# A change to a kernel

A Trainium2 kernel in raw Bass. Each change is traced through the code before it is run; then its result is given, and at the end why.

## The inputs

From the reference program:

~~~python
D_MODEL = 1024
BATCH = 1
SEQ = 1024
DEPTH = 2
DEC_BATCH = 8
DEC_SEQ = 4
PAST_LEN = 256
PAGE_SIZE = 128
N_META = 16
N_A_LAYERS = DEPTH // 2
N_B_LAYERS = DEPTH - N_A_LAYERS
CONV_WIDTH = 3
N_HEADS = 16
HEAD_DIM = D_MODEL // N_HEADS
ATTN_DIM = N_HEADS * HEAD_DIM
D_FF = 4 * D_MODEL
Q_BLOCK = 128
RMS_EPS = 1e-6
FORGET_BIAS = 3.0
NEG_INF = -1e30
kernel_name = "yoco_shortconv_fox_decoder_step"
_drawn_inputs = setup_inputs
def setup_inputs(seed: int = 0) -> dict:
    key = jax.random.key(seed)
    ks = jax.random.split(key, 26)
    f32 = jnp.float32
    n_pages = PAST_LEN // PAGE_SIZE
    n_used = DEC_BATCH * n_pages
    n_pool = (5 * n_used + 3) // 4
    def nrm(k, shape, scale):
        return scale * jax.random.normal(k, shape, f32)
    return {
        "x_prompt": nrm(ks[0], (BATCH, SEQ, D_MODEL), 1.0),
        "x_sample": nrm(ks[1], (DEC_BATCH, DEC_SEQ, D_MODEL), 1.0),
        "cache_k": nrm(ks[2], (n_pool, PAGE_SIZE, N_HEADS, HEAD_DIM), 1.0),
        "cache_v": nrm(ks[3], (n_pool, PAGE_SIZE, N_HEADS, HEAD_DIM), 1.0),
        "cache_logf": jax.nn.log_sigmoid(FORGET_BIAS + nrm(ks[4], (n_pool, PAGE_SIZE, N_HEADS), 1.0)),
        "state_conv": nrm(ks[5], (N_A_LAYERS, DEC_BATCH, CONV_WIDTH - 1, D_MODEL), 1.0),
        "page_table": jax.random.permutation(ks[6], n_pool)[:n_used].reshape(DEC_BATCH, n_pages).astype(jnp.int32),
        "meta_tokens": nrm(ks[7], (N_META, D_MODEL), 1.0),
        "norm_mix": 1.0 + nrm(ks[8], (DEPTH, D_MODEL), 0.02),
        "norm_mlp": 1.0 + nrm(ks[9], (DEPTH, D_MODEL), 0.02),
        "conv_w_in": nrm(ks[10], (N_A_LAYERS, D_MODEL, 3 * D_MODEL), D_MODEL ** -0.5),
        "conv_w": nrm(ks[11], (N_A_LAYERS, CONV_WIDTH, D_MODEL), CONV_WIDTH ** -0.5),
        "conv_w_out": nrm(ks[12], (N_A_LAYERS, D_MODEL, D_MODEL), D_MODEL ** -0.5),
        "norm_kv": 1.0 + nrm(ks[13], (D_MODEL,), 0.02),
        "w_kv": nrm(ks[14], (D_MODEL, 2 * ATTN_DIM), D_MODEL ** -0.5),
        "k_norm": 1.0 + nrm(ks[15], (HEAD_DIM,), 0.02),
        "w_f": nrm(ks[16], (D_MODEL, N_HEADS), 0.5 * D_MODEL ** -0.5),
        "b_f": FORGET_BIAS + nrm(ks[17], (N_HEADS,), 0.1),
        "w_q": nrm(ks[18], (N_B_LAYERS, D_MODEL, ATTN_DIM), D_MODEL ** -0.5),
        "q_norm": 1.0 + nrm(ks[19], (N_B_LAYERS, HEAD_DIM), 0.02),
        "w_o": nrm(ks[20], (N_B_LAYERS, ATTN_DIM, D_MODEL), ATTN_DIM ** -0.5),
        "mlp_w1": nrm(ks[21], (DEPTH, D_MODEL, D_FF), D_MODEL ** -0.5),
        "mlp_w2": nrm(ks[22], (DEPTH, D_FF, D_MODEL), D_FF ** -0.5),
    }
def setup_inputs(seed=0):
    import zlib
    import numpy as np
    out = dict(_drawn_inputs(seed))
    spreads = {}
    factors = {'norm_mlp': 2.736, 'norm_kv': 2.733, 'k_norm': 8.193, 'q_norm': 8.0, 'cache_logf': 16.632}
    for name, (base, spread) in spreads.items():
        noise = np.random.default_rng([zlib.crc32(name.encode()), seed]).standard_normal(out[name].shape)
        drawn = base * np.exp(spread * noise) if base else spread * noise
        out[name] = __import__('jax').numpy.asarray(drawn.astype(out[name].dtype))
    for name, factor in factors.items():
        out[name] = (out[name] * factor).astype(out[name].dtype)
    return out
~~~

## The kernel

This version passes the check below. Parts that the changes do not touch are left out, as marked.

~~~python
from contextlib import ExitStack
import numpy as np
import concourse.bass as bass
from concourse import mybir
F32 = mybir.dt.float32
F32R = mybir.dt.float32r
I32 = mybir.dt.int32
ALU = mybir.AluOpType
ACT = mybir.ActivationFunctionType
P = 128
D = 1024
KC = D // P
# ... lines 13 to 15 left out
DB, DQ = 8, 4
NS = DB * DQ
TOK = NPR + NS
# ... lines 19 to 21 left out
NH, HD = 16, 64
PAST, PAGE = 256, 128
NPAGE = PAST // PAGE
# ... lines 25 to 115 left out
HEADS = NH
# ... lines 117 to 155 left out
KEYS = PAST + NS
D_TURN, D_ROWS, D_OUT = 4, 5, 6
SLOT = 7
TURN_AT = [{0: 0, 2: 1, 4: 2, 5: 3}] + [{0: 0, 2: 1, 4: 2}] * (DB - 1)
def trunk(nc, a, out):
    ctx = ExitStack()
    with ctx:
        at = [nc.sbuf_base + (-nc.sbuf_base) % 32]
        def place(name, shape, dt=F32, offset=None):
# ... lines 165 to 170 left out
        ACC, _ = place("acc", [P, KC, T])
        hid0 = at[0]
        HH, hid1 = place("hid_hi", [P, KC, T], F32R)
        HL, _ = place("hid_lo", [P, KC, T], F32R)
# ... lines 175 to 181 left out
        KSS, o = place("k_sample_t", [P, KC, NS], offset=o)
# ... lines 183 to 188 left out
        assert staged <= o - 4 * KC * NS
        QS, _ = place("q_all", [P, KC, T], offset=hid1)
        IN, _ = place("tokens_in", [P, NT, D], offset=hid0)
# ... lines 192 to 194 left out
        WL, _ = place("w_lo", [P, 2, KC, P], F32R)
        IDR, _ = place("ident", [P, P], F32R)
# ... lines 197 to 199 left out
        MASK, _ = place("mask", [P, P], F32R, offset=ones0)
# ... lines 201 to 205 left out
        LF, _ = place("gate_logits", [NH, T])
        CST, cst1 = place("conv_states", [P, KC, DB * (CW - 1)], offset=lf0)
        UL, _ = place("conv_last", [P, KC, (DB + 1) * (CW - 1)], offset=cst1)
        VIN, _ = place("vectors_in", [N_VEC, P], offset=lf0 + 1088)
        att0 = at[0]
        XH, _ = place("x_hi", [P, KC, T], F32R)
        XL, _ = place("x_lo", [P, KC, T], F32R)
        R, _ = place("rms_inv", [P, T])
# ... lines 214 to 222 left out
        TRI, _ = place("token_rms_inv", [P, NT], offset=o)
        ot0 = at[0]
        OT, _ = place("out_tiles", [P, NT, P])
# ... lines 226 to 232 left out
        STI, _ = place("states_in", [DB * (CW - 1), D], offset=kw0)
        CO, _ = place("conv_out", [(DB + 1) * (CW - 1), D], offset=kw0)
        YO, _ = place("y_out", [P, NT, D], offset=att0)
        WFR, o = place("wf_raw", [P, KC, NH], offset=kwe)
        WFX, o = place("wf_hi_lo", [P, KC, 3 * NH], F32R, offset=o)
        BF, _ = place("b_f", [NH, 1], offset=att1)
        PTAB, o = place("page_ids", [1, DB * NPAGE], I32, offset=att1 + 32)
# ... lines 240 to 293 left out
        LFX, _ = place("gate_logits_lo", [NH, T], offset=hid1 + slot * 2)
        LT, _ = place("logf_tiles", [P, NT, NH], offset=hid1 + slot * 5)
        MASKF, _ = place("mask_f32", [P, P], offset=hid1 + slot * 5 + 1024)
# ... lines 297 to 311 left out
            def put(name, shape, dt=F32):
                t, where[0] = place(name, shape, dt, offset=where[0])
                assert where[0] <= att1, (name, where[0] - att1)
                return t
            return put, where
        put, prompt_end = areas(att0)
        VH = put("v_hi", [P, 2, NT, P], F32R)
        VL = put("v_lo", [P, 2, NT, P], F32R)
        PF = put("probs_f32", [P, 2, 768])
        PBH = put("probs_hi", [P, HI_RING, 768], F32R)
        PBL = put("probs_lo", [P, HI_RING, 768], F32R)
        PF8 = put("tail_f32", [P, 2, TAIL])
        P8H = put("tail_hi", [P, 2, TAIL], F32R)
        P8L = put("tail_lo", [P, 2, TAIL], F32R)
        INV = put("inv_sums", [P, NPR])
        OS = put("o_and_sums", [P, 2, NPR])
        SM = put("sums_spread", [65, 2, 16])
        SI = put("inv_spread", [65, 2, 16])
        late = prompt_end[0]
        VRAW = put("v_raw", [P, NT, P])
        for tiles, name in ((QA, "q_hi_ext2"), (CK, "k_hi_ext2")):
            tiles.append(put(name, [P, NPR], F32R))
        HQ = NH * DQ
        QBW = (2 * HQ + 2 * DQ) * KC + HQ + 2 * DQ
        put, decode_end = areas(att0)
        VPG = put("v_page", [P, NPAGE, D])
        KTH = put("k_t_hi", [P, KC, KEYS], F32R)
        KTL = put("k_t_lo", [P, KC, KEYS], F32R)
        VPH = put("v_page_hi", [P, NPAGE, D], F32R)
        VD = put("v_new_hi_hi_lo", [3 * NS, D], F32R)
        VN, _ = place("v_new", [3 * NS, D], offset=decode_end[0])
        VPL = put("v_page_lo", [P, NPAGE, D], F32R)
# ... lines 344 to 350 stand in the diff
        CSF = put("past_sums", [NH, DB * KEYS])
        CSH = put("sums_hi", [NH, KEYS], F32R)
        CSL = put("sums_lo", [NH, KEYS], F32R)
# ... lines 354 to 360 stand in the diff
        M4 = put("mask_new", [HQ, DQ])
        MB = put("mask_by_seq", [HQ, DB, NS])
        MBC = put("mask_row", [HQ, KEYS])
        DST = put("d_stats", [HQ, 3, 2])
        MW, _ = place("mask_wide", [HQ, NH, DQ], offset=heads0 + 128)
        put, early = areas(att1 - 4 * (2 * NPAGE * D + DB * NPAGE * NH))
        assert early[0] >= max(late_end[0], prompt_end[0]), (early[0], late_end[0], prompt_end[0])
        KPG = put("k_page", [P, 2, NPAGE, D])
        LPG = put("logf_page", [P, DB * NPAGE, NH])
        CS = CSF[:, :].rearrange("h (b k) -> h b k", b=DB)
        UP = T2[:, 0:CW - 1 + NPR]
        US = T2[:, CW - 1 + NPR:CW - 1 + NPR + DB * (DQ + CW - 1)].rearrange("p (b t) -> p b t", b=DB)
        PS = ctx.enter_context(nc.psum_tensor("ps", [P, 8, 512], F32))
        def banks(x):
            return x.rearrange("p (g w) -> p g w", g=G)
        def sem(name):
            return ctx.enter_context(nc.semaphore(name))
        in_loaded = [sem(f"in_loaded{t}") for t in range(NT)]
        vec_loaded, gate_w_loaded, dx_done = sem("vec_loaded"), sem("gate_w_loaded"), sem("dx_done")
        w_loaded = [sem("w_loaded0"), sem("w_loaded1")]
        w_hi, w_lo = sem("w_hi"), sem("w_lo")
        unit_done, unit_read = sem("unit_done"), sem("unit_read")
        aux_done, aux_read = sem("aux_done"), sem("aux_read")
        const_ready, zero_ready, heads_zero = sem("const_ready"), sem("zero_ready"), sem("heads_zero")
        x_free = sem("x_free")
        x_hi, x_lo, x_sq, x_ssq = sem("x_hi"), sem("x_lo"), sem("x_sq"), sem("x_ssq")
# ... lines 387 to 400 left out
        conv_stored = sem("conv_stored")
        st_hi, st_lo, ks_kept = sem("st_hi"), sem("st_lo"), sem("ks_kept")
        st_kept = [sem("st_kept0"), sem("st_kept1")]
        z_sq, z_hi, z_lo, z_inv, z_fin = sem("z_sq"), sem("z_hi"), sem("z_lo"), sem("z_inv"), sem("z_fin")
        kv_stored = sem("kv_stored")
        gate_hi, gate_lo = sem("gate_hi"), sem("gate_lo")
        bf_loaded, gate_step, gate_act = sem("bf_loaded"), sem("gate_step"), sem("gate_act")
        logf_stored, c_stored = sem("logf_stored"), sem("c_stored")
        lt_kept = sem("lt_kept")
        p_const, p_round, ext_ready, p_wide = sem("p_const"), sem("p_round"), sem("ext_ready"), sem("p_wide")
        h_loaded = [sem(f"h_loaded{i}") for i in range(SETS)]
        x_loaded, sm_loaded, inv_stored, inv_loaded = (
            [sem(f"{x}{i}") for i in range(2)]
            for x in ("x_loaded", "sm_loaded", "inv_stored", "inv_loaded"))
        v_loaded, v_hi, v_lo = sem("v_loaded"), sem("v_hi"), sem("v_lo")
        mx_done, red_done, nm_ready, nm_kept = sem("mx_done"), sem("red_done"), sem("nm_ready"), sem("nm_kept")
        st_done, e_done, h_done, l_done = sem("st_done"), sem("e_done"), sem("h_done"), sem("l_done")
        pv_done, acc_free = sem("pv_done"), sem("acc_free")
        m_init, v_zero, vo_ones, inv_done, o_fin = sem("m_init"), sem("v_zero"), sem("vo_ones"), sem("inv_done"), sem("o_fin")
        ids_loaded, lp_loaded, vn_loaded = sem("ids_loaded"), sem("lp_loaded"), sem("vn_loaded")
        dk_loaded, dv_loaded = [sem(f"dk_loaded{i}") for i in range(2)], sem("dv_loaded")
        d_const, d_mask, d_sums, ex_ready = sem("d_const"), sem("d_mask"), sem("d_sums"), sem("ex_ready")
        kn_hi, kn_lo, vn_hi, vn_lo = sem("kn_hi"), sem("kn_lo"), sem("vn_hi"), sem("vn_lo")
        past_done, past_kept, mb_ready = sem("past_done"), sem("past_kept"), sem("mb_ready")
        dt_done, dt_hi, dt_used = sem("dt_done"), sem("dt_hi"), sem("dt_used")
        qc_hi, qc_lo, dv_hi, dv_lo = sem("qc_hi"), sem("qc_lo"), sem("dv_hi"), sem("dv_lo")
# ... lines 427 to 432 stand in the diff
            if not isinstance(value, (int, np.integer)) or value > 0:
                eng.wait_ge(s, value)
        wait_value = {}
        def ge_apart(eng, s, value):
            if not isinstance(value, (int, np.integer)):
                if eng not in wait_value:
                    wait_value[eng] = eng.alloc_register("wait_value")
                eng.reg_add(wait_value[eng], value, 0)
                eng.wait_ge(const_ready, 1)
                eng.wait_ge(s, wait_value[eng])
            else:
                ge(eng, s, value)
        def sides(t):
            return 128 * t, min(128, TOK - 128 * t)
        pe, act, dve, pool, sp = nc.tensor, nc.scalar, nc.vector, nc.gpsimd, nc.sync
        def ax_in(t, c):
            return AX_IN + 2 * t + c + (2 if t >= VEC_AT else 0)
        def bank_in(n):
            return 4 + n % 4
        def load_unit(w, row0, col0, c, i=0, stride=2):
            u = c + stride * i
            ge_apart(sp, w_lo, u - 1)
            src = w.rearrange("(k p) n -> p k n", p=P)[:, row0:row0 + KC, bass.ds(col0, P)] \
                if isinstance(row0, int) else \
                w.rearrange("(k p) n -> p k n", p=P)[:, bass.ds(row0, KC), bass.ds(col0, P)]
            sp.dma_start(RAW[:, c % 2], src).then_inc(w_loaded[c % 2], 16)
# ... lines 459 to 465 left out
        def cut_unit(c, i=0, stride=2):
# ... lines 467 to 470 left out
            dve.tensor_tensor(WL[:, s], RAW[:, s], WH[:, s].bitcast(F32), ALU.subtract).then_inc(w_lo, 1)
# ... lines 472 to 493 left out
        def residual_lo(split, m):
            dve.wait_ge(x_hi, 8 * SPLIT_AT[split] + m + 1)
            dve.scalar_tensor_tensor(XL[:, m], ACC[:, m], vecs[:, bass.ds(SPLITS[split] + m, 1)],
                                     XH[:, m].bitcast(F32), ALU.mult, ALU.subtract).then_inc(x_lo, 1)
# ... lines 498 to 500 left out
        def rms_split_lo(s):
            dve.wait_ge(ssq_hi, s)
            dve.tensor_tensor(T2R[:, :], T2[:, 0:T], T1R[:, :].bitcast(F32), ALU.subtract).then_inc(ssq_lo, 1)
        def column_sums(first, weights, wait, hi=None, groups=range(G)):
# ... lines 505 to 602 left out
        def a_cut(B, n):
# ... lines 604 to 606 left out
            dve.tensor_tensor(flat(SL[n]), flat(W_SRC[n]), flat(SH[n]).bitcast(F32), ALU.subtract).then_inc(a_lo, 1)
        def a_sums(B, x):
            a11, a12, a21, a22 = (flat(RAWA[q]) for q in ("a11", "a12", "a21", "a22"))
            if x == 1:
                dve.wait_ge(a_loaded[1], 32 * B + 32)
                dve.tensor_tensor(flat(S1F), a21, a22, ALU.add).then_inc(a_sum, 1)
            elif x == 2:
                dve.wait_ge(a_loaded[0], 32 * B + 32)
                dve.wait_ge(a_sum, 4 * B + 1)
                dve.tensor_tensor(a21, a21, a11, ALU.subtract).then_inc(a_sum, 1)
            elif x == 3:
                dve.wait_ge(a_sum, 4 * B + 2)
                dve.tensor_tensor(flat(S2F), a21, a22, ALU.add).then_inc(a_sum, 1)
            else:
                dve.wait_ge(a_sum, 4 * B + 3)
                dve.tensor_tensor(flat(S4F), a12, flat(S2F), ALU.subtract).then_inc(a_sum, 1)
# ... lines 623 to 714 left out
        def op_lo(n, pieces, raw):
            dve.tensor_tensor(h_flat(pieces[1], n), h_flat(raw, n), h_flat(pieces[0], n).bitcast(F32), ALU.subtract)               .then_inc(second_lo, 1)
# ... lines 717 to 734 left out
        def hidden_sum(l, g, x):
# ... lines 736 to 753 left out
            dve.tensor_tensor(t[to], t[p], t[q], ALU.subtract).then_inc(h_sum, 1)
        def weight_sum(l, g, x):
# ... lines 756 to 758 left out
            if x == 1:
                dve.wait_ge(w_in["C"], weights_in(l, g, "C"))
                dve.wait_ge(w_in["D"], weights_in(l, g, "D"))
                to, p, q, op = "E", "C", "D", ALU.add
            elif x == 2:
                dve.wait_ge(w_in["A"], weights_in(l, g, "A"))
                to, p, q, op = "C", "C", "A", ALU.subtract
            elif x == 3:
                if g:
                    dve.wait_ge(down_done, steps_done(l, STEPS * (g - 1) + 4))
                to, p, q, op = "F", "C", "D", ALU.add
            else:
# ... lines 771 to 773 left out
                to, p, q, op = "G", "B", "F", ALU.subtract
            dve.tensor_tensor(t[to], t[p], t[q], op).then_inc(w_sum, 1)
        def second_add(l, i):
# ... lines 777 to 786 left out
            for to in targets:
                mm = dve.tensor_tensor(two(to), pair(PAIRS2[l][i]), two(to), ALU.add)
# ... lines 789 to 794 left out
        def add_u(l, m0, h):
            dve.wait_ge(down_read, second_at(l, NP2 - 5, 3))
            to = ACC[:, m0:m0 + KC // 2, HALF * h:HALF * h + HALF]
            dve.tensor_tensor(to, to, U[:, :, :], ALU.add).then_inc(w_sum, 1)
        def plain_add(l, m):
# ... lines 800 to 802 left out
            dve.tensor_tensor(x, PS[:, b:b + 4, 0:QW], x, ALU.add).then_inc(down_read, 2)
        def x_first(k):
            dve.tensor_tensor(XOF[1][:, k], half(ACC[:, k], 1), half(ACC[:, k], 0), ALU.subtract).then_inc(w_sum, 1)
# ... lines 806 to 819 left out
        def u_sum(B, x):
# ... lines 821 to 839 left out
            dve.tensor_tensor(two(to), pair(p), two(other), ALU.add).then_inc(m_read, 1)
# ... lines 841 to 887 left out
        def reduce_max(h, u):
# ... lines 889 to 899 left out
            else:
                i, a, b = x
                to = NMX[:, i - 1, 1 + a // 512:2 + a // 512]
                if b == max_rows(i)[0] + P:
# ... lines 904 to 906 left out
                    dve.tensor_tensor_reduce(out=MASKED_ROW[n][:, 0:b - a], in0=PS[:, bank, 0:b - a],
                                             in1=WIDE_MASK[n][:, 512 - (b - a):512], scale=1.0, scalar=-3e38,
                                             op0=ALU.add, op1=ALU.max, accum_out=to).then_inc(red_done, 1)
# ... lines 910 to 926 left out
        def logits(t):
            h, g = divmod(t, NG)
            if h == HEADS:
# ... lines 930 to 970 left out
        def probs_lo(t):
# ... lines 972 to 976 left out
            dve.tensor_tensor(PBL[:, t % HI_RING, 0:nb * w], PF[:, t % 2, 0:nb * w],
                              PBH[:, t % HI_RING, 0:nb * w].bitcast(F32), ALU.subtract).then_inc(l_done, 1)
            if g == NG - 1:
                dve.tensor_tensor(P8L[0:TAIL, h % 2], PF8[0:TAIL, h % 2], P8H[0:TAIL, h % 2].bitcast(F32),
                                  ALU.subtract).then_inc(l_done, 1)
# ... lines 982 to 989 left out
        def values_lo(h):
# ... lines 991 to 993 left out
            dve.tensor_tensor(VL[:, hh, :, own], v_raw(m)[:, :, own], VH[:, hh, :, own].bitcast(F32), ALU.subtract)\
# ... lines 995 to 1055 left out
        def q_blocks(low, hh):
            w, first = 2 * HQ + 2 * DQ, HQ * low + DQ * hh
# ... lines 1058 to 1065 left out
        def d_keys_lo(b, x):
            dve.wait_ge(dt_hi, 4 * b + x + 1)
            dve.tensor_tensor(KTL[d_part(x)], ps_turned(), KTH[d_part(x)].bitcast(F32), ALU.subtract).then_inc(dt_used, 1)
# ... lines 1069 to 1074 left out
        def d_queries_lo(b):
            dve.wait_ge(qc_hi, 3 * (b + 1))
            for hh in range(2):
                dve.tensor_tensor(q_blocks(1, hh), d_queries(b, hh), q_blocks(0, hh).bitcast(F32), ALU.subtract)\
                   .then_inc(qc_lo, 1)
            dve.scalar_tensor_tensor(CSL[:, :], CS[:, b], -1.0 / SCALE, CSH[:, :].bitcast(F32),
                                     ALU.mult, ALU.subtract).then_inc(qc_lo, 1)
        def d_logits(b):
# ... lines 1083 to 1088 left out
            out = PS[0:HQ, D_ROWS, 0:KEYS]
            pairs = PS[0:2 * HQ, D_ROWS, 0:KEYS]
            for m in range(KC):
                both = QB2[:, 2 * HQ * m:2 * HQ * m + 2 * HQ]
                if m < KC - 1:
                    pe.matmul(pairs, both, KTH[:, m], start=(m == 0), stop=False)
                pe.matmul(out, both[:, 0:HQ], KTL[:, m], start=False, stop=False)
            pe.matmul(out, EX[:, :], CSH[:, :], start=False, stop=False)
            pe.matmul(out, EX[:, :], CSL[:, :], start=False, stop=False)
            pe.matmul(pairs, both, KTH[:, KC - 1], start=False, stop=True).then_inc(ds_done, 1)
        def d_cross(b):
            act.wait_ge(ds_done, b + 1)
            ge(act, ds_used, b)
            act.activation(SX[:, :], PS[HQ:2 * HQ, D_ROWS, 0:KEYS], ACT.Copy).then_inc(dx_done, 1)
        def d_max(b):
# ... lines 1104 to 1108 left out
            dve.tensor_tensor(MBX[:, :], MBC[:, :], SX[:, :], ALU.add).then_inc(dx_done, 1)
            dve.wait_ge(dx_done, 2 * b + 2)
            dve.tensor_tensor_reduce(out=SD[:, 0:KEYS], in0=PS[0:HQ, D_ROWS, 0:KEYS], in1=MBX[:, :], scale=-SCALE,
                                     scalar=3e38, op0=ALU.add, op1=ALU.min, accum_out=DST[:, 0, c:c + 1])\
               .then_inc(ds_used, 1)
        def d_exp(b):
            c = b % 2
            act.wait_ge(ds_used, b + 1)
            act.activation(SD[:, 0:KEYS], SD[:, 0:KEYS], ACT.Exp, scale=-1.0, bias=DST[:, 0, c:c + 1],
                           accum_out=DST[:, 1, c:c + 1]).then_inc(de_done, 1)
        def d_norm(b):
            c = b % 2
            dve.wait_ge(de_done, b + 1)
            dve.reciprocal(DST[:, 2, c:c + 1], DST[:, 1, c:c + 1]).then_inc(dn_done, 1)
            dve.wait_ge(dn_done, 4 * b + 1)
            dve.tensor_scalar(SD[:, KEYS:KEYS + NS], SD[:, PAST:KEYS], DST[:, 2, c:c + 1], None, ALU.mult).then_inc(dn_done, 1)
            dve.tensor_scalar(SD[:, KEYS + NS:KEYS + 2 * NS], SD[:, PAST:KEYS], DST[:, 2, c:c + 1], None, ALU.mult)\
               .then_inc(dn_done, 1)
            dve.wait_ge(dn_done, 4 * b + 3)
            dve.tensor_scalar(SD[:, 0:KEYS], SD[:, 0:KEYS], DST[:, 2, c:c + 1], None, ALU.mult).then_inc(dn_done, 1)
        def ps_probs():
            return PS[:, D_ROWS, KEYS:KEYS + (NPAGE + 1) * HQ]
        def d_turn_probs(b):
            ge(pe, dp_used, 2 * b)
            pe.wait_ge(dn_done, 4 * b + 4)
            for g in range(NPAGE + 1):
                keys = min(P, KEYS + 2 * NS - P * g)
                mm = pe.transpose(PS[0:keys, D_ROWS, KEYS + HQ * g:KEYS + HQ * g + HQ], SD[:, P * g:P * g + keys],
                                  ident[0:HQ, 0:HQ])
            mm.then_inc(dp_done, 1)
# ... lines 1139 to 1151 stand in the diff
            ge(act, dw_done, 2 * b)
            act.activation(VPH[:, :, :], VPG[:, :, :], ACT.Copy).then_inc(dv_hi, 1)
        def d_values_lo(b, g=None):
            dve.wait_ge(dv_hi, b + 1)
            dve.wait_ge(vn_lo, 1)
            pages = slice(0, NPAGE) if g is None else slice(g, g + 1)
            dve.tensor_tensor(VPL[:, pages, :], VPG[:, pages, :], VPH[:, pages, :].bitcast(F32), ALU.subtract)\
               .then_inc(dv_lo, NPAGE if g is None else 1)
        def d_weigh(b, h):
            if h == 0:
                if b == 0:
                    pe.wait_ge(acc_free, 3 * HEADS)
                    pe.wait_ge(vn_lo, 1)
                pe.wait_ge(dv_lo, NPAGE * (b + 1))
# ... lines 1166 to 1181 stand in the diff
            ge(pe, do_used, 4 * b)
            for m in range(KC):
                mm = pe.transpose(PS[:, D_TURN, HQ * m:HQ * m + HQ], OD[:, P * m:P * m + P], ident[0:HQ, 0:HQ])
            mm.then_inc(do_done, 1)
        def d_output(b):
            act.wait_ge(do_done, b + 1)
            w = HQ + 2 * DQ
            for hh in range(2):
                for m0, m1 in ((0, KC - 1), (KC - 1, KC)):
                    half = slice(HD * hh, HD * hh + HD)
                    src = PS[half, D_TURN, w * m0 + DQ * hh:w * (m1 - 1) + DQ * hh + DQ] if m1 - m0 == 1 else \
                        PS[half, D_TURN, DQ * hh:DQ * hh + w * (KC - 1)].rearrange("p (m x) -> p m x", x=w)[:, :, 0:DQ]
                    to = QS[half, m0, NPR + DQ * b:NPR + DQ * b + DQ] if m1 - m0 == 1 else \
                        QS[half, m0:m1, NPR + DQ * b:NPR + DQ * b + DQ]
                    act.activation(to, src, ACT.Copy).then_inc(do_used, 1)
        def o_split_hi(m):
            act.wait_ge(st_done, NG * HEADS)
            act.wait_ge(o_fin, 2 * m + 2)
            act.activation(HH[:, m, 0:2 * GW], QS[:, m, 0:2 * GW], ACT.Copy).then_inc(o_hi, 1)
        def o_split_lo(m):
            dve.wait_ge(o_hi, m + 1)
            dve.tensor_tensor(HL[:, m, 0:2 * GW], QS[:, m, 0:2 * GW], HH[:, m, 0:2 * GW].bitcast(F32), ALU.subtract)\
               .then_inc(o_lo, 1)
        def o_rest_hi(m):
            act.wait_ge(o_fin, HEADS)
            act.activation(HH[:, m, 2 * GW:NPR], QS[:, m, 2 * GW:NPR], ACT.Copy).then_inc(rest_hi, 1)
        def o_rest_lo(m):
            dve.wait_ge(rest_hi, m + 1)
            dve.tensor_tensor(HL[:, m, 2 * GW:NPR], QS[:, m, 2 * GW:NPR], HH[:, m, 2 * GW:NPR].bitcast(F32),
                              ALU.subtract).then_inc(rest_lo, 1)
# ... lines 1212 to 1218 left out
        def attention_loaders(stage_out):
# ... lines 1220 to 1246 left out
            def load_inverse(h):
                m, hh = head(h)
                own, _ = halves(hh)
                sp.wait_ge(inv_done, h + 1)
                sp.dma_start(inv_rows[h].rearrange("(p x) -> p x", x=16), SI[:, hh]).then_inc(inv_stored[hh], 16)
                sp.wait_ge(inv_stored[hh], 16 * (m + 1))
                ge(sp, o_fin, h - 1)
                sp.dma_start(INV[own, :], inv_rows[h:h + 1].to_broadcast([HD, NPR])).then_inc(inv_loaded[hh], 16)
# ... lines 1255 to 1271 left out
            def load_pages(cache, to, index, done, pages=range(NPAGE)):
# ... lines 1273 to 1277 left out
            def load_k(b, pages=range(NPAGE)):
                ge(sp, dt_done, 4 * (b - 1))
                load_pages(a["cache_k"], KPG[:, b % 2], NPAGE * b, dk_loaded[b % 2], pages)
            def load_v_pages(b):
                ge(sp, dv_lo, NPAGE * b)
                load_pages(a["cache_v"], VPG, NPAGE * b, dv_loaded)
# ... lines 1284 to 1287 left out
            def load_o(n):
                load_unit(a["w_o"][0], 0, P * (n % KC), U_O + n)
            def prompt_loads():
                for h in range(HEADS):
                    if h:
                        if h + 1 < HEADS:
                            load_cross(h + 1)
                        if h + 2 < HEADS:
                            load_head(h + 2)
                        spread_sums(h - 1)
                        load_inverse(h - 1)
                    if h % 2 == 0 and h + 2 < HEADS:
                        load_v(h // 2 + 1)
                    if h == 3:
                        stage_out(2 * KC - 2)
                    if h == 6:
                        stage_out(2 * KC - 1)
                    if h == 7:
                        sp.wait_ge(st_kept[0], 32 * KC)
                        sp.wait_ge(st_kept[1], 32 * KC)
                    if 7 <= h < 7 + DB * NPAGE // 2:
                        load_logf(2 * h - 14)
                        load_logf(2 * h - 13)
                    if 8 <= h < 8 + 2 * NPAGE:
                        load_k((h - 8) // NPAGE, [(h - 8) % NPAGE])
                spread_sums(HEADS - 1)
                sp.wait_ge(pv_done, NG * HEADS)
# ... lines 1315 to 1322 stand in the diff
                    if n + 1 < DB:
                        load_k(n + 1)
                    load_v_pages(n)
                    load_o(n + 3)
            return load_head, load_cross, attention_loads
        def extend(n):
            pool.memset(CK[n][EXT].bitcast(F32), 0.0).then_inc(ext_ready, 1)
            pool.wait_ge(ext_ready, 4 * n + 1)
            pool.memset(QA[n][EXT].bitcast(F32), 0.0).then_inc(ext_ready, 1)
            pool.wait_ge(ext_ready, 4 * n + 2)
            pool.memset(CK[n][HD:HD + 1].bitcast(F32), 1.0).then_inc(ext_ready, 1)
            pool.wait_ge(ext_ready, 4 * n + 3)
            pool.memset(QA[n][HD:HD + 3].bitcast(F32), 1.0).then_inc(ext_ready, 1)
            pool.wait_ge(ext_ready, 4 * n + 4)
        def wide_mask(n):
            pool.memset(WIDE_MASK[n][:, :], 0.0).then_inc(p_const, 1)
            pool.wait_ge(p_const, 3 + n)
            pool.affine_select(out=WIDE_MASK[n][:, :], in_=WIDE_MASK[n][:, :], compare_op=ALU.is_ge, fill=MASKED,
                               base=512 - P, pattern=[[-1, 512]], channel_multiplier=1).then_inc(p_wide, 1)
        def attention_pool():
            pool.wait_ge(unit_done, U_K)
            pool.wait_ge(x_ssq, 16)
            extend(0)
            pool.memset(MASKF[:, :], 0.0).then_inc(p_const, 1)
            pool.wait_ge(p_const, 1)
            pool.affine_select(out=MASKF[:, :], in_=MASKF[:, :], compare_op=ALU.is_ge, fill=MASKED, base=0,
                               pattern=[[-1, P]], channel_multiplier=1).then_inc(p_const, 1)
# ... lines 1350 to 1365 left out
            pool.wait_ge(v_lo, HEADS)
            pool.wait_ge(st_done, NG * (HEADS - 1))
# ... lines 1368 to 1371 left out
            pool.affine_select(out=EXF[:, :], in_=EXF[:, :], compare_op=ALU.is_ge, fill=0.0, base=0,
                               pattern=[[1, HQ]], channel_multiplier=-DQ).then_inc(d_const, 1)
# ... lines 1374 to 1376 left out
            pool.affine_select(out=EXF[:, :], in_=EXF[:, :], compare_op=ALU.is_ge, fill=0.0, base=DQ - 1,
                               pattern=[[-1, HQ]], channel_multiplier=DQ).then_inc(d_const, 1)
# ... lines 1379 to 1384 left out
        def attention_scalar(square, root, inverse, stage_hi):
# ... lines 1386 to 1390 left out
            for t in range(2, NG * HEADS):
# ... lines 1392 to 1396 left out
                if 0 <= h < HEADS - 1 and g in SHIFT_AT:
                    keep_shift(h + 1, SHIFT_AT[g])
                if 0 < h < HEADS - 1 and g == 0:
                    keep_shift(h, "C")
                elif h == HEADS - 2 and g == NG - 1:
# ... lines 1402 to 1411 left out
                    square(U_Q, KC - 1, 1)
                if t == 2 * NG + 3:
                    act.wait_ge(red_done, N_RED)
                    stage_hi(2 * KC - 2, QS[:, KC - 2, 0:NPR])
                if t == 3 * NG + 3:
                    round_unit(U_O + 1)
                if t == NG * (NORM_HEAD + G) + 3:
                    inverse(AX_Q + 3 * KC)
                if t == NG * (NORM_HEAD + G + 1) + 3:
                    stage_hi(2 * KC - 1, QS[:, KC - 1, 0:NPR])
                h, g = divmod(t, NG)
                if g == 2 and h < HEADS - 1:
                    values_hi(h + 1)
                if h == HEADS - 1 and g in (2, 4):
                    past_copy(g - 2)
                    past_copy(g - 1)
            for m in range(3):
                o_split_hi(m)
            keep_chunk(HEADS - 1, len(CHUNKS) - 1)
            act.wait_ge(pv_done, NG * HEADS)
            d_keys_hi(0, 0)
            o_split_hi(3)
            act.activation(KTH[:, :, PAST:KEYS], KSS[:, :, :], ACT.Copy).then_inc(kn_hi, 1)
            d_queries_hi(0)
            for x in range(1, 4):
                d_keys_hi(0, x)
# ... lines 1438 to 1449 stand in the diff
                    d_keys_hi(n, 1)
                d_probs_hi(n - 1)
                d_keys_hi(n, 2)
                d_keys_hi(n, 3)
                d_queries_hi(n)
                if n <= 4:
                    round_unit(U_O + n + 1)
                d_keep(n - 1)
                d_values_hi(n)
                d_output(n - 1)
                if 4 < n < DB - 1:
                    round_unit(U_O + n + 1)
                d_cross(n)
                if n < DB - 1:
                    d_keys_hi(n + 1, 0)
                d_exp(n)
                for m in range(2 * n - 2, min(2 * n, KC)):
                    o_rest_hi(m)
            d_probs_hi(DB - 1)
            round_unit(U_O + DB)
            d_keep(DB - 1)
            d_output(DB - 1)
            act.wait_ge(do_used, 4 * DB)
            act.activation(HH[:, :, NPR:T], QS[:, :, NPR:T], ACT.Copy).then_inc(rest_hi, 1)
            round_unit(U_O + DB + 1)
        def past_copy(g):
# ... lines 1476 to 1490 left out
        def attention_vector(head_lo, head_fin, stage_lo):
# ... lines 1492 to 1494 left out
            for t in range(NG * HEADS):
                h, g = divmod(t, NG)
                if t + 1 < NG * HEADS:
                    probs_lo(t + 1)
                if h + 1 < HEADS:
# ... lines 1500 to 1515 left out
                if t == NG * (NORM_HEAD + G) + 5:
                    dve.wait_ge(st_kept[0], 32 * KC)
                    head_fin(2 * KC - 1, 1, G_QN, QS[:, KC - 1])
                if t == NG * (NORM_HEAD + G + 1) + 5:
                    stage_lo(2 * KC - 1, QS[:, KC - 1, 0:NPR])
                if h and g == 4:
                    invert_sums(h - 1)
                if h and g == 7 and h < HEADS - 1:
                    divide(h - 1)
                if h == HEADS - 1:
                    if g == 1:
                        mask_rows()
                    if g == 4:
                        past_scan(0)
            for m in range(3):
                o_split_lo(m)
            dve.wait_ge(st_done, NG * HEADS)
            dve.memset(ones[:, :].bitcast(F32), 1.0).then_inc(const_ready, 1)
            d_keys_lo(0, 0)
            o_split_lo(3)
            dve.wait_ge(kn_hi, 1)
            dve.tensor_tensor(KTL[:, :, PAST:KEYS], KSS[:, :, :], KTH[:, :, PAST:KEYS].bitcast(F32),
                              ALU.subtract).then_inc(kn_lo, 1)
            d_queries_lo(0)
            invert_sums(HEADS - 1)
            for x in range(1, 4):
                d_keys_lo(0, x)
# ... lines 1543 to 1555 stand in the diff
            for n in range(1, DB):
                if n > 1:
                    d_keys_lo(n, 1)
                d_probs_lo(n - 1)
                if n == 1:
                    past_scan(1)
                d_keys_lo(n, 2)
                d_keys_lo(n, 3)
                d_queries_lo(n)
# ... lines 1565 to 1570 stand in the diff
                    cut_unit(U_O + n + 1)
                d_max(n)
                if n < DB - 1:
                    d_keys_lo(n + 1, 0)
                d_norm(n)
                for m in range(2 * n - 2, min(2 * n, KC)):
                    o_rest_lo(m)
                if n < DB - 1:
                    past_scan(n + 1)
# ... lines 1580 to 1585 stand in the diff
            add_prompt(DB - 1)
            cut_unit(U_O + DB + 1)
        def tail_ones():
            for hh in range(2):
                _, other = halves(hh)
                dve.memset(VH[:, hh, NT - 1, other].bitcast(F32), 0.0).then_inc(v_zero, 1)
            dve.memset(P8H[:, :, :].bitcast(F32), 0.0).then_inc(v_zero, 1)
            dve.memset(P8L[:, :, :].bitcast(F32), 0.0).then_inc(v_zero, 1)
            dve.wait_ge(v_zero, 6)
            for hh in range(2):
                _, other = halves(hh)
                dve.memset(VH[0:LASTP, hh, NT - 1, other].bitcast(F32), 1.0).then_inc(v_zero, 1)
        def mask_rows():
            dve.wait_ge(d_const, 11)
            dve.tensor_reduce(M4[:, :], MW[:, :, :].rearrange("r h j -> r j h"), mybir.AxisListType.X, ALU.add)\
               .then_inc(d_mask, 1)
            dve.wait_ge(d_mask, 1)
            for b in range(DB):
                dve.tensor_copy(MB[:, b, DQ * b:DQ * b + DQ], M4[:, :]).then_inc(d_mask, 1)
        def past_scan(b):
            dve.wait_ge(past_kept, 6)
            dve.tensor_tensor_scan(CS[:, b], heads1[0:NH, 0:1].bitcast(F32).to_broadcast([NH, KEYS]), CS[:, b],
                                   0.0, ALU.mult, ALU.add).then_inc(d_sums, 1)
        def add_prompt(n):
            dve.wait_ge(unit_done, U_O + n + 1)
            s = n % 2
            dve.tensor_tensor(banks(ACC[:, n])[:, 0:2], PS[:, 2 * s:2 * s + 2, 0:GW], banks(ACC[:, n])[:, 0:2], ALU.add)\
# ... lines 1613 to 1628 left out
        def uses_of(h, g):
            last_shift = NUSE - 1
            uses = [(h + 1, u) for u in uses_at(h)[g]] if h + 1 < HEADS else []
            if g == NG - 1 and NORM_HEAD <= h < NORM_HEAD + G:
                return uses + [h - NORM_HEAD]
            if g == 0 and 0 < h < HEADS - 1:
                return [(h, last_shift)] + uses
            if g == NG - 1 and h == HEADS - 2:
# ... lines 1637 to 1641 left out
        def attention_tensor():
# ... lines 1643 to 1646 left out
            for t in range(NG * HEADS):
                h, g = divmod(t, NG)
                if h == HEADS - 1 and g in (0, 2):
# ... lines 1650 to 1675 left out
        def past_turn(g):
            if g == 0:
                pe.wait_ge(lp_loaded, 16 * DB * NPAGE)
                pe.wait_ge(red_done, N_RED * HEADS)
                pe.wait_ge(nm_kept, N_SH * HEADS)
# ... lines 1681 to 1871 left out
        def _(scalar):
# ... lines 1873 to 2113 left out
            act.activation(LT[:, 0:NT - 1], PS[:, b, 0:NH * (NT - 1)].rearrange("p (t h) -> p t h", h=NH),
                           ACT.Copy).then_inc(lt_kept, 1)
            act.activation(LT[0:LAST, NT - 1], PS[0:LAST, b, NH * (NT - 1):NH * NT], ACT.Copy)\
               .then_inc(aux_read, 1)
            act.wait_ge(lt_kept, 1)
# ... lines 2119 to 2150 left out
        def _(vector):
# ... lines 2152 to 2160 left out
            def token_squares(t):
# ... lines 2162 to 2164 left out
                dve.tensor_tensor_reduce(out=T1[0:rows, 0:D], in0=IN[0:rows, t], in1=IN[0:rows, t], scale=1.0,
                                         scalar=0.0, op0=ALU.mult, op1=ALU.add, accum_out=TSQ[0:rows, t:t + 1])\
# ... lines 2167 to 2183 left out
            def hid_lo_of(n, j):
                dve.wait_ge(hid_hi, n + 1)
                dve.tensor_tensor(HL[:, j], T1[:, :], HH[:, j].bitcast(F32), ALU.subtract).then_inc(hid_lo, 1)
            T1P, T1S = T1[:, 0:NPR], T1[:, NPR:TOK].rearrange("p (b t) -> p b t", b=DB)
            RP, RS = R[:, 0:NPR], R[:, NPR:TOK].rearrange("p (b t) -> p b t", b=DB)
            def mixer(i, first=False):
                for m2 in range(2):
# ... lines 2191 to 2209 left out
                    for j in range(CW):
# ... lines 2211 to 2214 left out
                        for to, x in src:
                            if j == 0:
                                dve.tensor_scalar(to, x, tap, None, ALU.mult).then_inc(conv_step, 1)
                            else:
                                dve.scalar_tensor_tensor(to, x, tap, to, ALU.mult, ALU.add)\
# ... lines 2220 to 2229 left out
            def add_residual(c, i, m):
                u = c + 2 * i
                dve.wait_ge(unit_done, u + 1)
                dve.tensor_tensor(banks(ACC[:, m]), result(c), banks(ACC[:, m]), ALU.add).then_inc(unit_read, 1)
            def add_squares(f, m):
                dve.wait_ge(x_sq, (KC - 1) * f + m)
                dve.wait_ge(x_ssq, KC * f + m)
                dve.tensor_tensor(T2[:, 0:T], T2[:, 0:T], KW[:, m % 2], ALU.add).then_inc(x_ssq, 1)
            def gain(l, m):
                return vecs[:, SPLITS[F_SPLIT[l]] + m:SPLITS[F_SPLIT[l]] + m + 1]
            def norm_sum(l, m):
# ... lines 2241 to 2243 left out
                dve.tensor_tensor(T2[:, 0:T], T2[:, 0:T], T1[:, :], ALU.add).then_inc(x_ssq, 1)
            def x_first_lo(l, k):
                dve.wait_ge(xo_hi, 16 * l + k + 1)
                dve.scalar_tensor_tensor(XOL[1][:, k], XOF[1][:, k], gain(l, k), XOH[1][:, k].bitcast(F32), ALU.mult,
                                         ALU.subtract).then_inc(xo_lo, 1)
            def x_third(l, k):
                dve.wait_ge(xo_f32, 4 * l + k + 1)
                dve.scalar_tensor_tensor(XOF[4][:, k], half(ACC[:, k], 1), gain(l, k), XOF[4][:, k], ALU.mult, ALU.subtract)\
                   .then_inc(xo_sum, 1)
            def x_second(l, k):
                dve.wait_ge(xo_sum, 12 * l + k + 1)
                dve.scalar_tensor_tensor(XOF[3][:, k], half(ACC[:, k], 0), gain(l, k), XOF[4][:, k], ALU.mult, ALU.subtract)\
                   .then_inc(xo_sum, 1)
            def x_fourth(l, k):
                dve.wait_ge(xo_sum, 12 * l + 4 + k + 1)
                dve.scalar_tensor_tensor(XOF[5][:, k], half(ACC[:, 4 + k], 0), gain(l, 4 + k), XOF[3][:, k], ALU.mult,
                                         ALU.subtract).then_inc(xo_sum, 1)
            def x_sum_lo(l, i, n, k):
# ... lines 2262 to 2266 left out
                dve.tensor_tensor(XOL[n][:, k], XOF[n][:, k], XOH[n][:, k].bitcast(F32), ALU.subtract).then_inc(xo_lo, 1)
# ... lines 2268 to 2276 left out
            def plain_hidden_lo(l):
                dve.wait_ge(second_hi, NHI * l + 3)
                dve.tensor_tensor(HPL[:, :, :], HP[:, :, :], HPH[:, :, :].bitcast(F32), ALU.subtract).then_inc(second_lo, 1)
            def plain_weight_lo(l):
                dve.wait_ge(second_hi, NHI * l + 4)
                dve.tensor_tensor(W2PL[:, :, :], W2P[:, :, :], W2PH[:, :, :].bitcast(F32), ALU.subtract).then_inc(second_lo, 1)
# ... lines 2283 to 2428 left out
            dve.tensor_tensor(WFX[:, :, 2 * NH:3 * NH], WFR[:, :, :], WFX[:, :, 0:NH].bitcast(F32), ALU.subtract)\
# ... lines 2430 to 2433 left out
            def head_lo(u0, n, par):
                dve.wait_ge(z_sq, n + 1)
                dve.wait_ge(z_hi, n + 1)
                dve.tensor_tensor(SQ[u0][par][1][:, :], SQ[u0][par][0][:, :], T2R[:, :].bitcast(F32), ALU.subtract)\
# ... lines 2438 to 2442 left out
            def stage_lo(n, src):
                dve.wait_ge(st_hi, n + 1)
                staged_free(dve, n)
                dve.tensor_tensor(STL[staged_in(n)][:, :], src, STH[staged_in(n)][:, :].bitcast(F32), ALU.subtract)\
# ... lines 2447 to 2478 left out
            dve.tensor_tensor(LF[:, :], LF[:, :], LFX[:, :], ALU.add).then_inc(gate_lo, 1)
# ... lines 2480 to 2482 left out
            dve.tensor_scalar(Z[:, :], Z[:, :], BF[:, 0:1], None, ALU.add).then_inc(gate_step, 1)
# ... lines 2484 to 2486 left out
            dve.tensor_scalar(ZU[:, :], ZE[:, :], 1.0, None, ALU.add).then_inc(gate_step, 1)
            dve.wait_ge(gate_act, 2)
            dve.scalar_tensor_tensor(ZU[:, :], ZU[:, :], 1.0, ZE[:, :], ALU.subtract, ALU.subtract)\
               .then_inc(gate_step, 1)
            dve.wait_ge(gate_step, 5)
            dve.tensor_tensor(LF[:, :], LF[:, :], ZU[:, :], ALU.subtract).then_inc(gate_step, 1)
            dve.wait_ge(gate_step, 6)
            dve.scalar_tensor_tensor(LF[:, :], Z[:, :], 0.0, LF[:, :], ALU.min, ALU.subtract).then_inc(gate_step, 1)
# ... lines 2495 to 2501 left out
            dve.tensor_tensor_scan(C8[:, :], heads1[0:NH, 0:1].bitcast(F32).to_broadcast([NH, NPR]), LF[:, 0:NPR],
                                   0.0, ALU.mult, ALU.add).then_inc(gate_step, 1)
# ... lines 2504 to 2508 left out
            dve.tensor_tensor(CL8[:, :], C8[:, :], CH8[:, :].bitcast(F32), ALU.subtract).then_inc(gate_step, 1)
# ... lines 2510 to 2549 left out
            for m in range(KC):
                dve.wait_ge(unit_done, U_OS + m + 1)
                dve.tensor_tensor(ACC[:, m, 2 * GW:T], PS[:, G * (m % 2), 0:GW], ACC[:, m, 2 * GW:T], ALU.add)\
# ... lines 2553 to 2734 left out
    for name, shape in _OUTS:
# ... lines 2736 to 2739 left out
~~~

## The check

Each version is built for the chip and then run in the instruction-level simulator with its race detector on. The run must end, and the outputs must be finite and agree with the reference within bounds. A version can fail by a data race, a semaphore race, a deadlock, NaN or inf, wrong values, a read of memory that it has not written, or a refusal by the build. The simulator fills memory that was never written with NaN and refuses most reads of bytes that still belong to an earlier tile.

## Change 1, to the kernel above

~~~diff
--- before.py
+++ after.py
@@ -344,7 +344,7 @@
         SX = put("d_cross", [HQ, KEYS])
         MBX = put("mask_and_cross", [HQ, KEYS])
         OD = put("d_out", [HQ, D])
-        DPL = put("d_probs_t_lo", [P, NPAGE, HQ], F32R)
+        DPT = put("d_probs_t_hi_lo", [P, NPAGE + 1, 2 * HQ], F32R)
         assert decode_end[0] <= late, (decode_end[0], late)
         put, late_end = areas(late)
         QB2 = put("q_blocks_hi_lo", [P, QBW], F32R)
@@ -354,7 +354,6 @@
         WIDE_MASK.append(place("mask_wide_next", [P, 512], offset=late_end[0] - 8 * KEYS)[0])
         MASKED_ROW.append(place("masked_next", [P, 512], offset=late_end[0])[0])
         assert late_end[0] - 8 * KEYS >= prompt_end[0]
-        DPH = put("d_probs_t_hi", [P, NPAGE + 1, HQ], F32R)
         SD = put("d_probs", [HQ, KEYS + 2 * NS])
         EX = put("expand", [NH, HQ], F32R)
         EXF = put("expand_f32", [NH, HQ])
@@ -427,6 +426,7 @@
         ds_done, ds_used, de_done, dn_done = sem("ds_done"), sem("ds_used"), sem("de_done"), sem("dn_done")
         dp_done, dp_hi, dp_used = sem("dp_done"), sem("dp_hi"), sem("dp_used")
         dw_done, dw_kept, do_done, do_used = sem("dw_done"), sem("dw_kept"), sem("do_done"), sem("do_used")
+        dw_cross = lt_kept
         o_hi, o_lo, rest_hi, rest_lo = sem("o_hi"), sem("o_lo"), sem("rest_hi"), sem("rest_lo")
         y_stored = sem("y_stored")
         def ge(eng, s, value):
@@ -1139,13 +1139,12 @@
         def d_probs_hi(b):
             act.wait_ge(dp_done, b + 1)
             ge(act, dw_done, 2 * b)
-            act.activation(DPH[:, :, :].rearrange("p g r -> p (g r)"), ps_probs(), ACT.Copy).then_inc(dp_hi, 1)
+            act.activation(DPT[:, :, 0:HQ], ps_probs().rearrange("p (g r) -> p g r", r=HQ), ACT.Copy).then_inc(dp_hi, 1)
         def d_probs_lo(b):
             dve.wait_ge(dp_hi, b + 1)
-            dve.tensor_tensor(DPL[:, :, :].rearrange("p g r -> p (g r)"), ps_probs()[:, 0:NPAGE * HQ],
-                              DPH[:, 0:NPAGE, :].rearrange("p g r -> p (g r)").bitcast(F32), ALU.subtract)\
-               .then_inc(dp_used, 1)
-            low = DPH[NS:2 * NS, NPAGE, :]
+            dve.tensor_tensor(DPT[:, 0:NPAGE, HQ:2 * HQ], ps_probs()[:, 0:NPAGE * HQ].rearrange("p (g r) -> p g r", r=HQ),
+                              DPT[:, 0:NPAGE, 0:HQ].bitcast(F32), ALU.subtract).then_inc(dp_used, 1)
+            low = DPT[NS:2 * NS, NPAGE, 0:HQ]
             dve.tensor_tensor(low, ps_probs()[NS:2 * NS, NPAGE * HQ:], low.bitcast(F32), ALU.subtract).then_inc(dp_used, 1)
         def d_values_hi(b):
             act.wait_ge(dv_loaded, 32 * (b + 1))
@@ -1166,16 +1165,22 @@
                 pe.wait_ge(dp_used, 2 * b + 2)
                 ge(pe, dw_kept, 2 * b)
             f = slice(512 * h, 512 * h + 512)
-            for g in range(NPAGE):
-                for n in range(3):
-                    pe.matmul(PS[0:HQ, D_OUT + h, :], (DPL if n == 1 else DPH)[:, g], (VPL if n == 2 else VPH)[:, g, f],
-                              start=(g == 0 and n == 0), stop=False)
-            pe.matmul(PS[0:HQ, D_OUT + h, :], DPH[0:3 * NS, NPAGE], VD[:, f], start=False, stop=True).then_inc(dw_done, 1)
+            out, pairs = PS[0:HQ, D_OUT + h, :], PS[0:2 * HQ, D_OUT + h, :]
+            pe.matmul(pairs, DPT[:, 0], VPH[:, 0, f], start=True, stop=False)
+            pe.matmul(out, DPT[:, 0, 0:HQ], VPL[:, 0, f], start=False, stop=False)
+            pe.matmul(out, DPT[:, 1, 0:HQ], VPL[:, 1, f], start=False, stop=False)
+            pe.matmul(out, DPT[0:3 * NS, NPAGE, 0:HQ], VD[:, f], start=False, stop=False)
+            pe.matmul(pairs, DPT[:, 1], VPH[:, 1, f], start=False, stop=True).then_inc(dw_done, 1)
         def d_keep(b):
             ge(act, do_done, b)
             for h in range(2):
                 act.wait_ge(dw_done, 2 * b + h + 1)
-                act.activation(OD[:, 512 * h:512 * h + 512], PS[0:HQ, D_OUT + h, :], ACT.Copy).then_inc(dw_kept, 1)
+                act.activation(OD[:, 512 * h:512 * h + 512], PS[HQ:2 * HQ, D_OUT + h, :], ACT.Copy).then_inc(dw_cross, 1)
+        def d_sum(b):
+            for h in range(2):
+                dve.wait_ge(dw_cross, 1 + 2 * b + h + 1)
+                x = OD[:, 512 * h:512 * h + 512]
+                dve.tensor_tensor(x, PS[0:HQ, D_OUT + h, :], x, ALU.add).then_inc(dw_kept, 1)
         def d_turn_out(b):
             pe.wait_ge(dw_kept, 2 * b + 2)
             pe.wait_ge(dt_used, 4 * min(b + 2, DB))
@@ -1315,8 +1320,8 @@
                 for x in range(3):
                     sp.dma_start(VN[NS * x:NS * x + NS, :], out["v_sample"].rearrange("b t h d -> (b t) (h d)"))\
                       .then_inc(vn_loaded, 16)
+                load_inverse(HEADS - 1)
                 load_v_pages(0)
-                load_inverse(HEADS - 1)
                 load_o(2)
                 load_o(3)
                 for n in range(1, DB):
@@ -1438,12 +1443,12 @@
                 o_split_hi(3 + x)
             act.wait_ge(vn_loaded, 48)
             act.activation(VD[:, :], VN[:, :], ACT.Copy).then_inc(vn_hi, 1)
-            d_values_hi(0)
             act.wait_ge(kn_lo, 1)
             o_split_hi(KC - 1)
             d_cross(0)
             d_keys_hi(1, 0)
             d_exp(0)
+            d_values_hi(0)
             d_keys_hi(1, 1)
             for n in range(1, DB):
                 if n > 1:
@@ -1543,13 +1548,13 @@
                 o_split_lo(3 + x)
             divide(HEADS - 2)
             divide(HEADS - 1)
-            dve.wait_ge(vn_hi, 1)
-            low = VD[2 * NS:3 * NS, :]
-            dve.tensor_tensor(low, VN[2 * NS:3 * NS, :], low.bitcast(F32), ALU.subtract).then_inc(vn_lo, 1)
             o_split_lo(KC - 1)
             d_max(0)
             d_keys_lo(1, 0)
             d_norm(0)
+            dve.wait_ge(vn_hi, 1)
+            low = VD[2 * NS:3 * NS, :]
+            dve.tensor_tensor(low, VN[2 * NS:3 * NS, :], low.bitcast(F32), ALU.subtract).then_inc(vn_lo, 1)
             d_values_lo(0, 0)
             d_keys_lo(1, 1)
             d_values_lo(0, 1)
@@ -1565,6 +1570,7 @@
                 if n <= 4:
                     add_prompt(n - 1)
                     cut_unit(U_O + n + 1)
+                d_sum(n - 1)
                 d_values_lo(n)
                 if 4 < n < DB - 1:
                     add_prompt(n - 1)
@@ -1580,6 +1586,7 @@
             d_probs_lo(DB - 1)
             add_prompt(DB - 2)
             cut_unit(U_O + DB)
+            d_sum(DB - 1)
             dve.wait_ge(rest_hi, KC + 1)
             dve.tensor_tensor(HL[:, :, NPR:T], QS[:, :, NPR:T], HH[:, :, NPR:T].bitcast(F32), ALU.subtract)\
                .then_inc(rest_lo, 1)
~~~

### Trace

1. The diff, hunk by hunk.
- Layout 1: `DPL` [P,2,64] becomes `DPT` [P,3,128], last tile of the decode area.
- Layout 2: `DPH` [P,3,64] leaves the late area; `SD`, `EX`, `EXF`, `M4`, `MB` and later tiles slide down.
- Semaphore: `dw_cross = lt_kept`.
- `d_probs_hi`/`d_probs_lo`: write the hi and lo halves of `DPT`, reading PSUM bank 5.
- `d_weigh`: five matmuls instead of seven, banks 6 and 7. `d_keep` now reads partitions 64 to 127, and the new `d_sum` on VectorE adds partitions 0 to 63.
- SP: `load_inverse(15)` goes before `load_v_pages(0)`.
- ScalarE: `d_values_hi(0)` moves after `d_exp(0)`.
- VectorE: the `vn_lo` subtraction moves after `d_norm(0)`; `d_sum(n - 1)` and `d_sum(DB - 1)` are added.

2. Arithmetic of `d_weigh`. HQ=64, NS=32, KEYS=288. `DPT[:, 0]` is [128,128], so `pairs` covers partitions 0-127 of bank 6+h: rows 0-63 get hi·Vhi, rows 64-127 lo·Vhi. `out` adds hi·Vlo for pages 0 and 1, then `DPT[0:96, 2, 0:64]` against `VD`. Rows 0-31 of that block are hi, rows 32-63 lo (through `low`), rows 64-95 hi, meeting V hi, V hi, V lo. All old terms remain. Does the clearing hold? The Trainium skill's PSUM page says the first matmul clears the bank over the quadrants written; the start matmul writes all four, and later ones accumulate. The unwritten `DPT[:, 2, 64:128]` is never an operand.

3. Order of `d_weigh`, `d_keep`, `d_sum`. For b=0: ScalarE waits dw_done 1, reads bank 6 rows 64-127, raises dw_cross; VectorE waits `1 + 2 * b + h + 1` = 2. The 1 is the earlier `.then_inc(lt_kept, 1)`, met by `act.wait_ge(lt_kept, 1)` long before. For b=3 the waits are 8 and 9, for b=7 they are 16 and 17, matching 1+16 increments. `dw_kept` stays at two per sequence, so PE's `ge(pe, dw_kept, 2 * b)` and `d_turn_out`'s `2 * b + 2` now follow both readers. `OD` is rewritten only after `ge(act, do_done, b)`. Closed on the printed increments.

4. `DPT` reuse. `d_probs_hi(b)` waits dw_done 2b, so both halves of sequence b-1 have been weighed; `d_probs_lo(b)` waits dp_hi b+1 and inherits that. `dp_used` still rises by two and PE waits 2b+2. The operands are SBUF and fp32 PSUM with at most one PSUM input per VectorE instruction, as the skill's PSUM page demands.

5. Queue order. Could the SP swap hang? `load_inverse(15)` waits inv_done 16, from `invert_sums(HEADS - 1)`, which stands after `d_queries_lo(0)` on VectorE. Nothing printed before it there needs `dv_loaded`; ScalarE's wait for it moved after `d_exp(0)`. `ge(sp, o_fin, 14)` needs head divisions from the prompt loop. Then `d_weigh(0)` needs `vn_lo` and dv_lo 2, both issued by VectorE after `d_norm(0)`. `d_sum(0)` in trip n=1 follows `d_probs_lo(0)` on VectorE, and ScalarE's `d_keep(0)` follows `d_probs_hi(0)`; neither `d_keys_hi(1, 3)` nor `d_queries_hi(1)` needs `d_sum(0)`. The aliased `VN`/`VPL` pair is kept in order because `d_values_lo` waits `vn_lo`. No cycle appears.

6. Decode area. Relative to att0: VPG 8192, KTH 17408, KTL 26624, VPH 34816, VD 38912, VPL 47104, SX 48256, MBX 49408, OD 53504, then DPT to 55040 instead of 54016. `late` is at least 49600 + 24·TAIL with HI_RING=2 (NT=9, NPR=1040); TAIL ≤ 128 partitions gives at most 52672, which the old assert would refuse. Hence HI_RING ≥ 3 and late ≥ 55744, so 55040 fits. `DPT` then lies over prompt tiles such as `OS`; its first writer on ScalarE comes after `o_split_hi(KC - 1)`, which waits o_fin 16, so the divisions are over.

7. Late area. Counting from the `late_end[0]` at which `MASKED_ROW.append(place("masked_next", [P, 512], offset=late_end[0])[0])` is placed, that buffer takes bytes 0-2048 without advancing the cursor. Before: DPH 0-768, SD 768-2176, EX 2176-2432, EXF 2432-2688. So the masked row lay only over `DPH` and `SD`, both decode-only tiles. After: SD 0-1408, EX 1408-1664, EXF 1664-1920, M4 from 1920, then MB. The masked row now covers all of `EX` and `EXF`, `M4`, and the start of `MB`.

8. Does anyone write `EXF` while the masked row is live? `attention_pool` waits `pool.wait_ge(v_lo, HEADS)` and `pool.wait_ge(st_done, NG * (HEADS - 1))`, then runs `affine_select` on `EXF` with `d_const`. That is still during the prompt attention, since `mask_rows()` needs d_const 11 at h=15, g=1. On the other side, `reduce_max` writes `MASKED_ROW[n][:, 0:b - a]` on VectorE; `uses_of(h, g)` places head h+1's maxima inside head h, so head 15's maxima run through head 14. Width: the mask has 512 columns and `a // 512` cuts the chunks, so a width of 512 (2048 bytes) is the natural full chunk; anything past 352 columns reaches `EX`, past 416 `EXF`.

9. Is there an order? `st_done` is raised by PE when head 14's logits are done, and those do not need head 15's last maxima. `v_lo` reaches 16 when VectorE does `values_lo(15)`; its hi part is issued at `if g == 2 and h < HEADS - 1`, so the last maxima of head 15 likely come after it in VectorE's queue. The wait on all of them, `pe.wait_ge(red_done, N_RED * HEADS)`, stands on PE in `past_turn`, not on the Pool queue. No printed Pool wait names `red_done`. The Pool write of `EXF` and a late VectorE write of the masked row are thus unordered. Before the change they touched different bytes.

10. What is unseen: the lines choosing `n`, `uses_at`, and lines 1368 to 1371. Both wide masks are filled identically by `wide_mask(n)`, so the second is a duplicate for other heads or parity, which makes use by head 15 likely though not shown. `M4` and `MB` are written by VectorE itself, after its own maxima.

11. Weighing. The new matmul split, `d_sum`, the reused semaphore and the moved loads all close on printed lines. The slide of `EX`/`EXF` under `masked_next`, caused by taking `DPH` out, leaves a Pool write and a VectorE write to the same SBUF bytes with nothing printed between them. A data race is forecast; the remaining doubt is the choice of `n` and the position of the last masked maximum.

Verdict before the run: it fails with a data race (chance of passing: 27 in 100).

### Result

The version failed with a data race.

~~~text
RaceCondition: Single-core race (core 0)
WRITE(masked_next_230) without proper synchronization with prior op WRITE(expand_f32_233) which is Pool instruction #40, but this WRITE is only synchronized with Pool instructions through #30.
Prior Instruction I-1938 :  PL TensorScalarAffineSelect wait:S[d_const]>=9 out=[dt.float32@expand_f32_233_set:[[64, 16], [1, 64]]] in=[R[Pool_zero], dt.float32@expand_f32_233_set:[[64, 16], [1, 64]]] base=3 pattern=[[-1, 64]] channel_multiplier=4 compare_op=AluOpType.is_ge fill_value=nan  update:S[d_const]++1
Current Instruction I-7914 : DVE TENSOR_TENSOR_REDUCE_ADD_MAX wait:S[red_done]>=223 out=[dt.float32@masked_next_230_set:[[512, 128], [1, 512]], dt.float32@max_parts_104_set+23:[[24, 128], [1, 1]]] in=[dt.float32@ps_set+2048:[[4096, 128], [1, 512]], dt.float32@mask_wide_next_229_set:[[512, 128], [1, 512]], -300000000000000000000000000000000000000, 1] isa_opcode=174 verify=True op_name=TENSOR_TENSOR_REDUCE_ADD_MAX rd1_en=True subdim=0 shape=CustomDveShape.TTSS imm2=0.0 row=2 perf_max=0 stateful=False 
~~~

## Trying a fix

Steps 7 to 9 found this: `expand_f32` is `EXF`, written by Pool instruction #40, and `masked_next` is the row that I-7914 writes 512 columns wide. The row needs 2048 bytes clear before `EX`; restoring the 768 that `DPH` took also clears `EX`, `M4` and `MB`.

~~~diff
--- before.py
+++ after.py
@@ -355,4 +355,5 @@
         MASKED_ROW.append(place("masked_next", [P, 512], offset=late_end[0])[0])
         assert late_end[0] - 8 * KEYS >= prompt_end[0]
+        late_end[0] += 4 * (NPAGE + 1) * HQ
         SD = put("d_probs", [HQ, KEYS + 2 * NS])
         EX = put("expand", [NH, HQ], F32R)
~~~

With 768 bytes reserved, `SD` runs from 768 to 2176 and `EX` starts at 2176, past the row's end at 2048. Every late tile from `SD` on regains its address in the passing kernel, so the space assertions see the old total. `DPT` stays in the decode area, where its end was already accepted by the build. The remaining risk is a later fault in `d_sum`, the reused semaphore or the longer `DPT`, none of which the failed run reached. Chance of passing: 87 in 100.

The patched version passed the check.

The run confirms that the overlap was the only fault the check met; the patched version was not run on a chip. The patch cures it: with 768 bytes reserved, `EX` starts past the end of the masked row, and no wait was added. It gives up the 768 bytes that the change had freed in the late area and leaves the rest of the change as it was. `d_sum`, the reused semaphore and the moved loads passed together, so none is proven alone.

## Why change 1 failed

The deciding rule is the one the race detector applies: two engines that write the same SBUF bytes need a synchronisation path between the two writes. Before the change the same two instructions touched different bytes, because `DPH` and `SD` filled the span that `place` lays the row over without reserving it. The layout alone was the protection.

A chip would be exposed too (not run): the Trainium skill's architecture page says engines run in parallel and meet only through semaphores, and a late masked row can overwrite `EXF`, from which `EX` is copied; `d_logits` multiplies by `EX`.

The trace in hindsight. The cause was the right one. Steps 7 to 9 decided it: the byte sums of the late area and the missing order between Pool and VectorE. Step 10's remark that `MB` is written by VectorE itself covers only part of the tile: the printed `tensor_copy` fills `DQ` of the `NS` columns for each sequence, so the others are likely filled in lines left out, on an engine not shown. Step 10 also rested on left-out lines for the choice of `n`, and step 9 on left-out lines around `values_lo` and of the Pool queue; the message settles that a full-width row goes to `masked_next` and that VectorE's known order with Pool ends before the write of `EXF`. That the row belongs to head 15 stays likely: the message does not name a head. No second fault was named, and none showed: the matmul split, `d_sum` and `dw_cross` stand unchanged in the patched version, which passed.

To carry over. When a tile is removed or resized in an area where another buffer is placed at a fixed cursor offset without reserving bytes, recompute which tiles now lie under that buffer, and check that every read or write of them is ordered with the buffer's own reads and writes wherever one of the two is a write.
